# A change to a kernel

A Trainium2 kernel in Tile for eight cores. Each change is traced through the code before it is run; then its result is given, and at the end why.

## The inputs

From the reference program:

~~~python
D_MODEL = 2048
BATCH = 1
SEQ = 512
DEPTH = 1
D_MIX = D_MODEL
D_LRU = D_MIX // 2
N_LRU_BLOCKS = 16
LRU_BLOCK = D_LRU // N_LRU_BLOCKS
CONV_WIDTH = 4
LRU_C = 8.0
D_ATT = D_MIX - D_LRU
ATT_HEAD_DIM = 128
N_ATT_HEADS = D_ATT // ATT_HEAD_DIM
Q_BLOCK = 128
D_FF = 4 * D_MODEL
N_MOD = 6
EPS = 1e-6
D_IN_PROJ = 2 * D_LRU + 3 * D_ATT + N_ATT_HEADS
kernel_name = "hymba_rglru_fox_sandwich_adaln"
_drawn_inputs = setup_float32
def setup_float32(seed: int = 0) -> dict:
    key = jax.random.key(0)
    ks = jax.random.split(key, 24)
    L, D = DEPTH, D_MODEL
    nrm = jax.random.normal
    def gain(k, n):
        return 1.0 + 0.05 * nrm(k, (L, n), jnp.float32)
    a0 = jax.random.uniform(ks[12], (L, D_LRU), jnp.float32, minval=0.9, maxval=0.999)
    return {
        "x": nrm(ks[0], (BATCH, SEQ, D), jnp.float32),
        "c": nrm(ks[1], (BATCH, D), jnp.float32),
        "w_ada": 0.5 * nrm(ks[2], (L, D, N_MOD * D), jnp.float32) * D ** -0.5,
        "b_ada": 0.01 * nrm(ks[3], (L, N_MOD * D), jnp.float32),
        "g_pre_mix": gain(ks[4], D),
        "g_post_mix": gain(ks[5], D),
        "g_pre_mlp": gain(ks[6], D),
        "g_post_mlp": gain(ks[7], D),
        "w_in": nrm(ks[8], (L, D, D_IN_PROJ), jnp.float32) * D ** -0.5,
        "conv_w": nrm(ks[9], (L, CONV_WIDTH, D_LRU), jnp.float32) * CONV_WIDTH ** -0.5,
        "conv_b": 0.01 * nrm(ks[10], (L, D_LRU), jnp.float32),
        "w_rg": nrm(ks[11], (L, N_LRU_BLOCKS, LRU_BLOCK, LRU_BLOCK), jnp.float32) * LRU_BLOCK ** -0.5,
        "b_rg": 0.01 * nrm(ks[13], (L, D_LRU), jnp.float32),
        "w_ig": nrm(ks[14], (L, N_LRU_BLOCKS, LRU_BLOCK, LRU_BLOCK), jnp.float32) * LRU_BLOCK ** -0.5,
        "b_ig": 0.01 * nrm(ks[15], (L, D_LRU), jnp.float32),
        "lru_lambda": jnp.log(a0) - jnp.log1p(-a0),
        "b_forget": jax.random.uniform(ks[16], (L, N_ATT_HEADS), jnp.float32, minval=1.0, maxval=4.0),
        "g_lru_out": gain(ks[17], D_LRU),
        "g_att_out": gain(ks[18], D_ATT),
        "w_out": nrm(ks[19], (L, D_MIX, D), jnp.float32) * D_MIX ** -0.5,
        "w_ff1": nrm(ks[20], (L, D, D_FF), jnp.float32) * D ** -0.5,
        "w_ff2": nrm(ks[21], (L, D_FF, D), jnp.float32) * D_FF ** -0.5,
    }
def setup_float32(seed=0):
    import zlib
    import numpy as np
    out = dict(_drawn_inputs(seed))
    spreads = {}
    factors = {'b_ada': 3.546,
     'g_pre_mix': 3.179,
     'g_post_mix': 3.594,
     'g_pre_mlp': 3.634,
     'g_post_mlp': 3.89,
     'conv_b': 8.0,
     'b_rg': 57.955,
     'b_ig': 48.554,
     'g_lru_out': 5.506,
     'g_att_out': 5.555}
    for name, (base, spread) in spreads.items():
        noise = np.random.default_rng([zlib.crc32(name.encode()), seed]).standard_normal(out[name].shape)
        drawn = base * np.exp(spread * noise) if base else spread * noise
        out[name] = __import__('jax').numpy.asarray(drawn.astype(out[name].dtype))
    for name, factor in factors.items():
        out[name] = (out[name] * factor).astype(out[name].dtype)
    return out
def setup_inputs():
    return {k: jnp.asarray(v).astype(jnp.bfloat16) for k, v in setup_float32(0).items()}
~~~

## The kernel

This version passes the check below. Parts that the changes do not touch are left out, as marked.

~~~python
import random
import numpy as np
import ml_dtypes
from concourse import mybir
import concourse.bass as bass
AF = mybir.ActivationFunctionType
ALU = mybir.AluOpType
BF = mybir.dt.bfloat16
F32 = mybir.dt.float32
AX = ("core_a", "core_b", "hbm")
NBF = ml_dtypes.bfloat16
EPS = 1e-6
D = 2048
AXX = mybir.AxisListType.X
def input_shard_spec():
    ch = (None, AX)
    return {
        "conv_w": (None, None, AX),
        "conv_b": ch, "b_rg": ch, "b_ig": ch, "lru_lambda": ch,
        "g_lru_out": ch, "g_att_out": ch,
        "w_rg": (None, AX, None, None), "w_ig": (None, AX, None, None),
        "c": (None, AX), "w_ada": (None, AX, None),
        "w_ff1": (None, None, AX), "w_ff2": (None, AX, None),
    }
def _consts():
    p = np.arange(128)
    ident = np.eye(128, dtype=np.float32)
    mask = np.where(p[None, :] > p[:, None], -1e30, 0.0).astype(np.float32)
    sel = np.zeros((128, 64), np.float32)
    sel[p, p % 16] = 1.0
    sel[p, 48 + p % 16] = 1.0
    ones = np.ones((128, 1), np.float32)
    upper = (p[:, None] <= p[None, 0:64]).astype(np.float32)
    gsel = (p[:, None] % 16 == p[None, :] % 16).astype(np.float32)
    return np.concatenate([ident, mask, sel, ones, upper, gsel], axis=1).astype(NBF)
LOOK = 0.4
TRIES = 150
SPREAD = 1.0
FILL = 0.43
TICK = 4.096
SHIFT = 9.57 % TICK
NEED = 1.9
HEAD = 14.0
WARM = (4.0, 95.0)
class _Sched:
    def __init__(self, nbanks):
        self.ops, self.nbanks = [], nbanks
    def op(self, eng, dur, fn, r=(), w=(), lat=0.0, alloc=None, pr=0.0, hard=False, dma=0.0, depth=0, cw=1.0):
        self.ops.append(dict(eng=eng, dur=dur if isinstance(dur, tuple) else (dur,) * len(eng), fn=fn, r=list(r), w=list(w), lat=lat, alloc=alloc, pr=pr, hard=hard, dma=dma, depth=depth, cw=cw, i=len(self.ops)))
    def run(self, banks, keep_warm):
        ops = self.ops
        lw, rd = {}, {}
        for o in ops:
            preds = {}
            for k in o["r"]:
                if k in lw:
                    preds[lw[k]] = None if k[0] == "@" else True
            for k in o["w"]:
                if k in lw and k[0] != "@":
                    preds[lw[k]] = True
                for q in rd.get(k, ()):
                    preds.setdefault(q, False)
            preds.pop(o["i"], None)
            for k in o["r"]:
                rd.setdefault(k, []).append(o["i"])
            for k in o["w"]:
                lw[k] = o["i"]
                rd[k] = []
            o["preds"] = preds
            o["succs"] = []
            o["psk"] = [k[1] for k in o["r"] if k[0] == "ps" and o["eng"] in ("A", "V", "AV")]
        lastS = None
        for o in ops:
            if o["eng"] == "S":
                if lastS is not None:
                    o["preds"].setdefault(lastS, None)
                lastS = o["i"]
        for o in ops:
            for p in o["preds"]:
                ops[p]["succs"].append(o["i"])
        users = {}
        for o in ops:
            for k in set(o["r"]) | set(o["w"]):
                if isinstance(k, tuple) and k[0] == "ps":
                    users.setdefault(k[1], set()).add(o["i"])
        hop = self.hop
        for o in reversed(ops):
            o["bl"] = min(o["dur"]) + o["lat"] + max([max(0.0, hop(o, ops[q])) + ops[q]["bl"] for q in o["succs"] if ops[q]["eng"] != "S" or o["eng"] == "S" or ops[q]["hard"]] or [0.0])
        best = None
        for seed in range(TRIES):
            r = self.attempt(seed, users)
            if r and (best is None or r[0] < best[0]):
                best = r
        _, order, bank_of = best
        self.B = {n: banks[b] for n, b in bank_of.items()}
        for o, e, st, fill in order:
            o["e"], o["st"] = e, st
            if fill:
                keep_warm(banks[fill[0]], fill[1])
            o["fn"](e) if len(o["eng"]) > 1 else o["fn"]()
    @staticmethod
    def hop(p, o):
        t = o["preds"][p["i"]]
        if t is None:
            return -p["lat"]
        if p["eng"] == "S":
            return 0.05
        return (0.25 if p["eng"] == "P" and o["eng"] != "P" else 0.0 if p["eng"] == "P" else 0.1)
    def attempt(self, seed, users):
# ... lines 110 to 113 left out
        free = {e: 0.0 for e in "PAVGS"}
        dma_free, sems = 0.0, []
        bank_free = [0.0] * self.nbanks
        bank_owner = [None] * self.nbanks
# ... lines 118 to 125 left out
        for o in ops:
            o["pl"] = o["bl"] + o["pr"] + (rng.gauss(0.0, SPREAD) if seed else 0.0)
        avail = [o for o in ops if not o["preds"]]
        for o in avail:
            o["rt"] = 0.0
        order = []
        while avail:
            best = None
            hi = {}
            for o in avail:
                for e in o["eng"]:
                    hi.setdefault(e, []).append((max(free[e], o["rt"]), o["pl"]))
            for o in avail:
                for n, e in enumerate(o["eng"]):
                    st = max(free[e], o["rt"])
                    if o["depth"] and len(sems) >= o["depth"]:
                        st = max(st, sems[-o["depth"]])
                    if len(o["eng"]) == 1:
                        for h, hb in hi[e]:
                            if hb > o["pl"] + 1.0 and st < h < st + LOOK and st + o["dur"][n] > h + 0.1:
                                st = h
# ... lines 147 to 187 left out
            if e == "S" and o["depth"]:
# ... lines 189 to 191 left out
                o["end"] = dma_free + 0.92
                sems.append(o["end"])
            elif e == "G" and o["dma"]:
                ds = max(st + 1.15, dma_free)
# ... lines 196 to 219 left out
def kernel(tc, ins, outs):
    nc = tc.nc
    v, s, g, te, sp = nc.vector, nc.scalar, nc.gpsimd, nc.tensor, nc.sync
    G8 = [list(range(8))]
    out = outs[0]
    cbn = _consts()
    cb_d = nc.inline_tensor(cbn, name="const_bf")
    Q = _Sched(8)
    op = Q.op
    B = lambda n: Q.B[n]
    ps = lambda n: ("ps", n)
    def mm(n):
        return max(0.03, n * 0.000512)
    def da(n, psum=False, ptr=0):
        return n / 1200 + (0.05 if psum else 0.093) + 0.093 * ptr
    def dv(n, x=1, ptr=0):
        return n / 960 / x + 0.065 + 0.059 * ptr
    def act_set(i):
        s.add_instruction(mybir.InstLoadActFuncSet(name=nc.get_next_instruction_name(), act_func_set_id=i, ins=[], outs=[]))
    def dep(a, b):
        tc.add_manual_dep(a.ins, b.ins.name, mybir.DependencyInfo(mybir.DependencyClass.Sync, mybir.DependencyReason.DATA), reason="load pacing")
    wq = []
    def wload(o, i, depth=4):
        d = sp.dma_start(out=o, in_=i)
        if len(wq) >= depth:
            dep(d, wq[-depth])
        wq.append(d)
        return d
    with tc.sbuf_pool(name="sb", bufs=1) as pool, tc.psum_pool(name="ps", bufs=1) as psum, tc.manual_schedule():
        T = {}
        shapes = {}
        def sb(shape, dt, name, tag=None):
            return pool.tile(shape, dt, name=name, tag=tag or name, bufs=1)
        def lazy(name, shape, dt, tag):
            shapes[name] = (shape, dt, tag)
        def L(name):
            if name not in T:
                sh, dt, tag = shapes[name]
                T[name] = pool.tile(sh, dt, name=name, tag=tag, bufs=1)
            return T[name]
        banks = [psum.tile([128, 512], F32, name=f"bank{i}", tag=f"bank{i}") for i in range(8)]
# ... lines 261 to 291 left out
        def wload_on(q, o, i, depth=4):
            d = q.dma_start(out=o, in_=i)
            if len(wq) >= depth:
                dep(d, wq[-depth])
            wq.append(d)
            return d
# ... lines 298 to 305 left out
        ident, mask, sel, onescol = cb[:, 0:128], cb[:, 128:256], cb[:, 256:320], cb[:, 320:321]
# ... lines 307 to 334 left out
        LAT = 1.9
        def ada_load(dst, c0, col, n, fake=0, depth=4):
            for i in range(n):
                op("S", 0.8, depth=depth, fn=(lambda: None) if i < fake else lambda i=i: wload(L(dst)[:, :, col + 512 * i:col + 512 * i + 512], wada[:, :, c0 + 512 * i:c0 + 512 * i + 512], depth), w=[(dst, col // 512 + i)], lat=LAT)
        def win_load(dst, sec, key, depth=4, ks=(0, 4, 8, 12), gate=None, gkey=None):
            for k in ks:
                def f(k=k):
                    d = wload((L("wv")[:, k:k + 4, 0:128] if dst is None else win[:, dst, k:k + 4, :]), wi[:, k:k + 4, sec, bass.ds(pid, 1), :].rearrange("p k r c -> p k (r c)"), depth)
                    if gate and k == ks[0]:
                        dep(d, T[gate])
                op("S", 0.73, depth=depth, fn=f, r=[gkey] if gkey and k == ks[0] else [], w=[(key, k)], lat=LAT)
# ... lines 346 to 359 left out
            win_load(3, 3, "wk")
            win_load(2, 2, "wq")
            xr8 = ins["x"][0].rearrange("(t r i) (g c) -> r i g t c", t=4, r=8, g=8)
            def xrow(j):
                sp.dma_start(out=xres[16 * j:16 * j + 16, :, :], in_=xr8[bass.ds(pid, 1), :, j].rearrange("r i t c -> (r i) t c"))
            def mixed(i):
                if i < 4:
                    wload(L("ada2")[:, :, 512 * i:512 * i + 512], wada[:, :, 4096 + 512 * i:4608 + 512 * i])
                else:
                    h, n = divmod(i - 4, 2)
                    wload(wout[:, h, 1024 * n:1024 * n + 1024], wo[:, h, bass.ds(pid, 1), 1024 * n:1024 * n + 1024].rearrange("p r n -> p (r n)"))
                xrow(i)
            for i in range(8):
                op("S", 0.89, depth=4, fn=lambda i=i: mixed(i), w=[("ada2", i) if i < 4 else ("wo", (i - 4) // 2, i % 2), ("xres", i)], lat=LAT)
            ada_load("ada2", 6144, 2048, 8)
        ss = sb([64, 2], F32, "ss")
        rstd = sb([64, 1], F32, "rstd")
        cs = sb([128, 2], F32, "cs")
        cact = sb([128, 2], BF, "cact")
        dgr = sb([64, 64], BF, "dgr")
        def x_stat():
            xr = lambda a, b: xown[:, 0, a:b]
            op("A", da(1024) + 0.09, lambda: s.activation(snd[0][0:64, 0:1152], xr(0, 1152), AF.Square, accum_out=ss[:, 0:1]), r=["x"], w=["ss0", "jk0"])
            def st():
                v.tensor_tensor_reduce(snd[1][0:64, 0:896], xr(1152, 2048), xr(1152, 2048), 1.0, 0.0, ALU.mult, ALU.add, ss[:, 1:2])
                v.tensor_scalar(ss[:, 1:2], ss[:, 1:2], 1.0 / D, EPS, ALU.mult, ALU.add)
            op("V", dv(1024) + 0.1, st, r=["x"], w=["ss1", "jk1"])
            def rs():
                s.activation(rstd[:], ss[:, 0:1], AF.Ln, scale=1.0 / D, bias=ss[:, 1:2])
                s.activation(rstd[:], rstd[:], AF.Exp, scale=-0.5)
            op("A", 0.5, rs, r=["ss0", "ss1", "tbl"], w=["rstd"])
            op("V", 0.15, lambda: v.tensor_scalar(dgr[:], ident[0:64, 0:64], rstd[:], None, ALU.mult), r=["rstd", "cb"], w=["dgr"])
            for c in range(4):
                def tr(c=c):
                    for i in range(4):
                        k = 4 * c + i
                        te.matmul(B(f"tp{c}")[:, i * 64:i * 64 + 64], xown[:, 0, k * 128:(k + 1) * 128], dgr[:], start=True, stop=True)
                op("P", 4 * 0.06, tr, r=["dgr", "x", "big1"], w=[ps(f"tp{c}")], alloc=f"tp{c}")
                op("AV", (da(256, True), dv(256)), lambda e, c=c: (s.copy if e == "A" else v.tensor_copy)(hloc[:, 4 * c:4 * c + 4, :], B(f"tp{c}")[:, 0:256].rearrange("p (k n) -> p k n", k=4)), r=[ps(f"tp{c}"), "big1"], w=[("hl", c)])
        def TS(t):
            return slice(t * 128, (t + 1) * 128)
        def silu():
            s.activation(cs[:], craw[:], AF.Exp, scale=-1.0)
        op("A", 0.11, silu, w=["cs0"], lat=3.0)
        def silu2():
            v.tensor_scalar(cs[:], cs[:], 1.0, None, ALU.add)
            v.reciprocal(cs[:], cs[:])
            v.tensor_tensor(cact[:], craw[:], cs[:], ALU.mult)
        op("V", 0.4, silu2, r=["cs0"], w=["cact"])
        x_stat()
        op("G", 2.0, lambda: None, w=["bfg"], lat=1.9)
        op("G", 4.0, lambda: None, w=["prow2", "prow1"], lat=3.0)
        pc = sb([128, 64], F32, "pc")
        b8 = sb([128, 96], F32, "b8")
        op("P", 0.1, lambda: te.transpose(B("bT")[:].bitcast(BF)[:, 0:96], brow[:], ident[0:96, 0:96]), r=["prow1"], w=[ps("bT")], alloc="bT")
        op("V", 0.2, lambda: v.tensor_scalar(b8[:], B("bT")[:].bitcast(BF)[:, 0:96], 0.125, None, ALU.mult), r=[ps("bT")], w=["b8"])
        for z in range(2):
            zs = slice(32 * z, 32 * z + 32)
            op("P", 0.1, lambda z=z, zs=zs: te.transpose(B(f"pT{z}")[:].bitcast(BF)[:, 0:32], prow[zs, :], ident[zs, zs]), r=["prow2" if z else "prow1"], w=[ps(f"pT{z}")], alloc=f"pT{z}")
            op("V", 0.13, lambda z=z, zs=zs: v.tensor_copy(pc[:, zs], B(f"pT{z}")[:].bitcast(BF)[:, 0:32]), r=[ps(f"pT{z}")], w=["pc1" if z == 0 else "pc"])
        gmix, gpre2, cw, cbias = pc[:, 0:16], pc[:, 42:58], pc[:, 32:36], pc[:, 36:37]
        lam, glru, gatt = pc[:, 39:40], pc[:, 40:41], pc[:, 41:42]
        def dmas1():
            g.tensor_copy(tri[:], cb[0:64, 321:385])
            g.memset(cf[:, 0:128], 1.0)
            g.tensor_copy(cf[:, 128:256], cb[:, 385:513])
            g.tensor_copy(cf[:, 256:384], cb[:, 0:128])
            for i, n in enumerate(["w_rg", "w_ig"]):
                for b in range(2):
                    g.dma_start(out=wgate[64 * b:64 * b + 64, i, 64 * b:64 * b + 64], in_=ins[n][0, b])
            for i, n in enumerate(["g_post_mix", "g_post_mlp"]):
                g.dma_start(out=gp16[:, i, :], in_=ins[n][0].rearrange("(k p) -> k p", p=128))
        spt = sb([128, 4], F32, "spt")
        n4 = sb([128, 3], F32, "n4")
        hb = sb([128, 2], F32, "hb")
        dg = sb([128, 4, 128], BF, "dg")
        def sp1():
            s.activation(spt[:, 0:1], lam, AF.Abs)
            s.activation(spt[:, 0:1], spt[:, 0:1], AF.Exp, scale=-1.0)
            s.activation(spt[:, 0:1], spt[:, 0:1], AF.Ln, bias=1.0)
        op("A", 0.6, sp1, r=["pc", "tbl"], w=["spt"])
        def sp2():
            v.tensor_scalar(spt[:, 1:2], lam, -1.0, 0.0, ALU.mult, ALU.max)
            v.tensor_tensor(spt[:, 0:1], spt[:, 0:1], spt[:, 1:2], ALU.add)
            v.tensor_scalar(n4[:, 0:1], spt[:, 0:1], -4.0, None, ALU.mult)
            v.tensor_scalar(n4[:, 1:2], spt[:, 0:1], -8.0, None, ALU.mult)
            T["n4"] = v.tensor_scalar(n4[:, 2:3], spt[:, 0:1], 4.0, None, ALU.mult)
        op("V", 0.45, sp2, r=["spt"], w=["n4"])
        def dgs():
            v.tensor_scalar(hb[:], pc[:, 37:39], 0.5, None, ALU.mult)
            for j in range(4):
                v.tensor_scalar(dg[:, j, :], ident, cw[:, j:j + 1], None, ALU.mult)
        op("V", 0.75, dgs, r=["pc"], w=["dg"])
        all_shared = [mod1[:], mod2[:], st_l[:], *[a[:] for a in st_a], *[a[:] for a in rs1], *[a[:] for a in hrow], *[a[:] for a in modg], lfr[:], h2T[:]]
        with tc.collective(replica_groups=G8, shared_outs=all_shared, sems=34) as cc:
            sems = list(cc.sems)
            def bcast(pairs, acquire, **kw):
                sem = sems.pop(0)
                inc = 0
                for o, i in pairs:
                    inc += cc.remote_dma_broadcast_einops(o, i, remote_sem=sem, **kw)
                cc.wait_inc(sem, inc, acquire=acquire)
            def mod_cols(w, wcol, ncols, bcol, name, after=(), pr=0.0):
                nm = "mp" + name
                m = sb([128, ncols], F32, "mine" + name)
                for c in range(0, ncols, 4):
                    def f(c=c):
                        for i in range(c, c + 4):
                            for k in range(2):
                                te.matmul(B(nm)[:, i:i + 1], L(w)[:, k, (wcol + i) * 128:(wcol + i + 1) * 128], cact[:, k:k + 1], start=k == 0, stop=k == 1)
                    op("P", 8 * 0.03, cw=0.02, fn=f, r=["cact", (w, (wcol + c) // 4), "rd" + w] + list(after), w=[ps(nm)], alloc=nm if c == 0 else None, pr=pr)
                op("V", 0.1, lambda: v.tensor_tensor(m[:], B(nm)[:, 0:ncols], b8[:, bcol:bcol + ncols], ALU.add), r=[ps(nm), "b8"], w=["m" + name])
                return m
            sc1 = sb([128, 16], F32, "sc1")
            sh1 = sb([128, 16], F32, "sh1")
            wsh = sb([128, 16, 8], F32, "wsh")
            shw = sb([128, 8], F32, "shw")
            wfs = early[:, 6272:6400].rearrange("p (k c) -> p k c", k=16)
            m1 = mod_cols("ada1", 0, 32, 0, "1")
            op("G", 0.1, lambda: bcast([(mod1[:], m1[:])], [mod1[:]], repeat="R p c -> S p R c"), r=["m1"], w=["mod1", "@m1"], lat=2.2)
            def f():
                v.tensor_reduce(sc1[:], mod1[:, :, 16:32].rearrange("p r c -> p c r"), AXX, ALU.add)
                v.scalar_tensor_tensor(sc1[:], sc1[:], 1.0, gmix, ALU.add, ALU.mult)
                T["sc1"] = v.tensor_reduce(sh1[:], mod1[:, :, 0:16].rearrange("p r c -> p c r"), AXX, ALU.add)
            op("V", 0.6, f, r=["mod1", "pc1"], w=["sc1"])
            gate_t = sb([1, 2], F32, "gate_t")
            def send(c, after=None):
                def f():
                    if after:
                        dep(g.memset(gate_t[:], 0.0), T[after])
                    bcast([(hTc[c], hloc[:, 4 * c:4 * c + 4, :].rearrange("p k n -> p (k n)"))], [hTc[c]], repeat="R p f -> S p R f")
                key = [] if after is None else ["sc1" if after == "sc1" else ("hm", int(after[2:]))]
                op("G", 0.1, f, r=[("hl", c), "big1", "@h"] + (["@m1"] if c >= NC0 else []) + key, w=[("ha", c), "@h"], lat=2.95, dma=1.46)
            def modulate(k0, k1):
                for k in range(k0, k1):
                    def f(e, k=k):
                        ap = hk(k, 0, 512)
                        if e == "A":
                            i_ = s.activation(ap, ap, AF.Identity, scale=sc1[:, k:k + 1], bias=sh1[:, k:k + 1])
                        else:
                            i_ = (v if e == "V" else g).tensor_scalar(ap, ap, sc1[:, k:k + 1], sh1[:, k:k + 1], ALU.mult, ALU.add)
                        T[f"hm{k}"] = i_
                    op("AV", (da(512, False, 2), dv(512, 4, 2)), f, r=["sc1", ("ha", k // 4)], w=[("hm", k)])
            def hk(k, a, b):
                return hTc[k // 4][:, a // 64:b // 64, 64 * (k % 4):64 * (k % 4) + 64]
            def proj(sec, a, b, name, wkey):
                for kb in range(0, 16, 4):
                    def f(kb=kb):
                        for k in range(kb, kb + 4):
                            te.matmul(B(name)[:, 0:b - a], L("wv")[:, k, :] if sec is None else win[:, sec, k, :], hk(k, a, b), start=k == 0, stop=k == 15)
                    op("P", 4 * mm(b - a), f, r=[(wkey, kb), "hTr"] + [("hm", k) for k in range(kb, kb + 4)] + (["rdwv"] if sec is None else []), w=[ps(name)], alloc=name if kb == 0 else None)
            def evict(dst, src, r, w, n=512):
                op("AV", (da(n, True), dv(n)), lambda e: (s.copy if e == "A" else v.tensor_copy)(dst(), src()), r=r, w=w)
            H = [slice(0, 256), slice(256, 512)]
            xcb = sb([128, 512], BF, "xcb")
            lr = lambda i, sl: L("lru")[:, i, sl]
            def lru_conv(h):
                up, xp = "up", f"xp{h}"
                evict(lambda: upad[:, 4 + 256 * h:260 + 256 * h], lambda: B(up)[:, H[h]], [ps(up)], [("upad", h)], 256)
                def f():
                    for j in range(4):
                        te.matmul(B(xp)[:, 0:256], dg[:, j, :], upad[:, 1 + j + 256 * h:257 + j + 256 * h], start=j == 0, stop=j == 3)
                op("P", 4 * mm(256), f, r=["dg", ("upad", h)] + ([("upad", 0)] if h else []), w=[ps(xp)], alloc=xp)
                op("A", da(256, True, 1), lambda: s.activation(xcb[:, H[h]], B(xp)[:, 0:256], AF.Identity, bias=cbias), r=[ps(xp), "pc"], w=[("xcb", h)])
            def lru_gates():
                for i in range(2):
                    op("P", mm(512), lambda i=i: te.matmul(B(f"gt{i}")[:], wgate[:, i, :], xcb[:], start=True, stop=True), r=["wgate", ("xcb", 0), ("xcb", 1)], w=[ps(f"gt{i}")], alloc=f"gt{i}")
                    op("A", da(512, True, 1), lambda i=i: s.activation(lr(i, F_), B(f"gt{i}")[:], AF.Tanh, scale=0.5, bias=hb[:, i:i + 1]), r=[ps(f"gt{i}"), "dg", "tbl", "rdada1"], w=lk(i))
                op("A", da(512, False, 2), lambda: s.activation(lr(2, F_), lr(0, F_), AF.Exp, scale=n4[:, 0:1], bias=n4[:, 0:1]), r=lk(0) + ["n4"], w=lk(2))
                op("A", da(512, False, 2), lambda: s.activation(lr(3, F_), lr(0, F_), AF.Exp, scale=n4[:, 1:2], bias=n4[:, 1:2]), r=lk(0) + ["n4"], w=lk(3))
                op("A", da(512, False, 2), lambda: s.activation(lr(4, F_), lr(0, F_), AF.Tanh, scale=n4[:, 2:3], bias=n4[:, 2:3]), r=lk(0) + ["n4", "tbl"], w=lk(4))
                def f2():
                    v.tensor_scalar(lr(3, F_), lr(3, F_), 1.0, None, ALU.add)
                    v.scalar_tensor_tensor(lr(4, F_), lr(4, F_), 1e-18, lr(3, F_), ALU.max, ALU.mult)
                op("V", 0.9, f2, r=lk(3), w=lk(4) + lk(3))
                op("V", dv(512), lambda: v.scalar_tensor_tensor(lr(1, F_), lr(1, F_), 1.0, xcb[:], ALU.add, ALU.mult), r=[("xcb", 0), ("xcb", 1)], w=lk(1))
            send(0)
            send(1)
            send(2, "sc1")
            modulate(0, 8)
            send(3, "hm3")
            modulate(8, 16)
            late_loads()
            op("G", 3.5, dmas1, r=["prow2", "big1", "@h", "cbr"], w=["cf", "wgate", "gp16"], lat=2.0)
            def f():
                v.tensor_tensor(wfs[:], wf[:], sc1[:].unsqueeze(2).to_broadcast([128, 16, 8]), ALU.mult)
                v.tensor_tensor(wsh[:], wf[:], sh1[:].unsqueeze(2).to_broadcast([128, 16, 8]), ALU.mult)
                v.tensor_reduce(shw[:], wsh[:].rearrange("p k c -> p c k"), AXX, ALU.add)
            op("V", 0.7, f, r=["sc1", "wf", "big1"], w=["shw", "wfs"])
# ... lines 549 to 551 left out
            def f():
                for k in range(16):
                    te.matmul(B("fl")[0:64, 0:8], hloc[:, k, :], wfs[:, k, :], start=k == 0, stop=False)
                te.matmul(B("fl")[0:64, 0:8], ones[:, 0:64], shw[:], start=False, stop=True)
            op("P", 0.6, cw=0.25, fn=f, r=["bfg", "big1", "wfs", "shw", "cf"] + [("hl", c) for c in range(4)], w=[ps("fl")], alloc="fl")
            op("V", 0.15, lambda: v.tensor_tensor(zf[:], B("fl")[0:64, 0:8], bfg[:], ALU.add), r=[ps("fl")], w=["zf"])
            def f():
                s.activation(lf[:], zf[:], AF.Abs)
                s.activation(lf[:], lf[:], AF.Exp, scale=-1.0)
                s.activation(lf[:], lf[:], AF.Ln, bias=1.0)
# ... lines 562 to 566 left out
            def f():
                v.memset(fpre[:], 0.0)
                for u in range(7):
                    v.tensor_tensor(fpre[:, u + 1:u + 2], fpre[:, u:u + 1], lfr[:, u:u + 1], ALU.add)
# ... lines 571 to 577 left out
            F_ = slice(0, 512)
# ... lines 579 to 581 left out
            F_ = slice(0, 512)
# ... lines 583 to 590 left out
            def f():
                for t in range(4):
                    te.transpose(B("vt")[:].bitcast(BF)[:, TS(t)], vT[:, TS(t)], ident)
            op("P", 4 * mm(128), f, r=["vT", "big1"], w=[ps("vt")], alloc="vt")
# ... lines 595 to 597 left out
            def f():
                te.matmul(B("nfp")[:], ones[0:64, :], fR.rearrange("p u j -> p (u j)"), start=True, stop=True)
            op("P", 4 * mm(512), cw=0.5, fn=f, r=["fR", "cf", "big1"], w=[ps("nfp")], alloc="nfp")
# ... lines 601 to 605 left out
            def f():
                s.activation(lr(4, F_), lr(4, F_), AF.Ln, scale=0.25)
                s.activation(lr(4, F_), lr(4, F_), AF.Exp, scale=0.5)
# ... lines 609 to 613 left out
            op("P", mm(512), lambda: te.matmul(B("slp")[0:1, :], onescol, sql[:], start=True, stop=True), r=["sql"] + [("sqa", b) for b in range(4)], w=[ps("slp")], alloc="slp")
# ... lines 615 to 627 left out
            rt = lambda: L("post")[:, 2048:3072].rearrange("p (h c) -> p h c", h=2)
            x2 = lambda: L("post")[:, 0:1024].rearrange("p (t c) -> p t c", t=4)
            fT = lambda: L("post")[:, 2048:4096].bitcast(BF).rearrange("p (f c) -> p f c", f=8)
            postdep = lk(0) + lk(1) + lk(2) + lk(3) + lk(4) + ["gq", "g2"]
            def attn(b):
                n = 128 * (b + 1)
                z = b % 2
                proj(2, 128 * b, 128 * b + 128, f"qp{b}", "wq")
                op("A", da(128, True), lambda: s.activation(qT[:, TS(b)], B(f"qp{b}")[:, 0:128], AF.Copy, scale=float(128 ** -0.5)), r=[ps(f"qp{b}")], w=[("qT", b)])
                def f():
                    S = B(f"S{b}")
                    te.matmul(S[:, 0:n], qT[:, TS(b)], kT[:, 0:n], start=True, stop=False)
                    te.matmul(S[:, n - 128:n], ident, mask, start=False, stop=True)
                op("P", mm(n) + mm(128), f, r=[("qT", b), "kT"], w=[ps(f"S{b}")], alloc=f"S{b}")
                op("V", dv(n), lambda: v.tensor_tensor_reduce(Lb[z][:, 0:n], B(f"S{b}")[:, 0:n], nF()[:, 0:n], -1.0, 1e30, ALU.add, ALU.min, mx[:, b, 0:1]), r=[ps(f"S{b}"), "nF"], w=[("L", z), ("mx", b)])
                op("A", da(n, False, 2), lambda: s.activation(Pb[z][:, 0:n], Lb[z][:, 0:n], AF.Exp, scale=-1.0, bias=mx[:, b, 0:1], accum_out=mx[:, b, 1:2]), r=[("L", z)], w=[("P", z), ("mx", b)])
                def f():
                    v.reciprocal(mx[:, b, 2:3], mx[:, b, 1:2])
                    v.tensor_scalar(Pb[z][:, 0:n], Pb[z][:, 0:n], mx[:, b, 2:3], None, ALU.mult)
                op("V", 0.2 + dv(n, 4, 1), f, w=[("P", z), ("mx", b)])
                def f():
                    for i in range(b + 1):
                        te.transpose(B(f"pt{b}")[:].bitcast(BF)[:, TS(i)], Pb[z][:, TS(i)], ident)
                op("P", (b + 1) * mm(128), f, r=[("P", z)], w=[ps(f"pt{b}")], alloc=f"pt{b}")
                op("AV", (da(n, True), dv(n, 2)), lambda e: (s.copy if e == "A" else v.tensor_copy)(PTb[z][:, 0:n], B(f"pt{b}")[:].bitcast(BF)[:, 0:n]), r=[ps(f"pt{b}")], w=[("PT", z)] + ([("upad", 0), ("upad", 1)] if z else []))
                def f():
                    for i in range(b + 1):
                        te.matmul(B(f"yp{b}")[:, 0:128], vS[:, i, :], PTb[z][:, TS(i)], start=i == 0, stop=i == b)
                op("P", (b + 1) * mm(128), f, r=[("PT", z)] + [("vS", i) for i in range(b + 1)], w=[ps(f"yp{b}")], alloc=f"yp{b}")
                op("A", da(128, True), lambda: s.activation(sqa[:, TS(b)], B(f"yp{b}")[:, 0:128], AF.Square), r=[ps(f"yp{b}")], w=[("sqa", b)])
                op("V", dv(128), lambda: v.tensor_copy(ya[:, TS(b)], B(f"yp{b}")[:, 0:128]), r=[ps(f"yp{b}")], w=[("ya", b)])
                op("P", mm(128), lambda: te.matmul(B(f"sap{b}")[0:1, 0:128], onescol, sqa[:, TS(b)], start=True, stop=True), r=[("sqa", b)], w=[ps(f"sap{b}")], alloc=f"sap{b}")
                op("AV", (da(128, True), dv(128)), lambda e: (s.copy if e == "A" else v.tensor_copy)(sar(TS(b)), B(f"sap{b}")[0:1, 0:128]), r=[ps(f"sap{b}"), "st_l"], w=[("sar", b)])
                op("G", 0.1, lambda: bcast([(st_a[b][:], sar(TS(b)))], [st_a[b][:]], repeat="R i f -> S (R i) f"), r=[("sar", b)], w=[("st_a", b)], lat=2.2)
            def norm_half(h, nm, st, src, sl, r, w):
                n = sl.stop - sl.start
                gn = [glru, gatt][h]
                op("P", mm(n), cw=0.06, fn=lambda: te.matmul(B(nm)[:, 0:n], ones8[:], st, start=True, stop=True), r=[r[0]], w=[ps(nm)], alloc=nm)
                def f():
                    s.activation(rt()[:, h, sl], B(nm)[:, 0:n], AF.Ln, scale=1.0 / 1024, bias=eps[:])
                    s.activation(rt()[:, h, sl], rt()[:, h, sl], AF.Exp, scale=-0.5)
                op("A", da(n, True, 1) + da(n) + 0.15, f, r=[ps(nm), "tbl"] , w=postdep + ["rt" + nm] if nm == "rl" else ["rt" + nm])
                op("V", dv(n), lambda: v.scalar_tensor_tensor(yn[:, h, sl], src[:, sl], gn, rt()[:, h, sl], ALU.mult, ALU.mult), r=["rt" + nm, r[1], "pc"], w=[w])
            norm_half(0, "rl", st_l[:], yl, F_, ["st_l", "yl"], "yn0")
            op("V", 0.0, lambda: None, r=["yn0"], w=["postok"])
            e16 = sb([16, 2, 128], BF, "e16")
            op("V", 0.6, lambda: v.tensor_copy(e16[:].rearrange("p q (j i) -> p q j i", j=8), identf[0:16, 0:16].rearrange("p (j q) -> p q j", q=2).unsqueeze(3).to_broadcast([16, 2, 8, 16])), r=["cf"], w=["e16"])
            gtile = [sb([128, 256], F32, f"gt{i}") for i in range(2)]
            def gate_row(wcol, bcol, i, name, after=(), pr=0.0):
                m = mod_cols("ada2", wcol, 16, bcol, name, after, pr)
                gc = sb([128, 16], F32, "gc" + name)
                op("G", 0.1, lambda: bcast([(modg[i][:], m[:])], [modg[i][:]], repeat="R p c -> S p R c"), r=["m" + name], w=["modg" + name], lat=20.0 if i else 2.6)
                op("V", 0.25, lambda: v.tensor_reduce(gc[:], modg[i][:].rearrange("p r c -> p c r"), AXX, ALU.add), r=["modg" + name], w=["gc" + name])
                op("P", 0.2, lambda: te.transpose(B("mt" + name)[0:16, 0:128], gc[:], identf), r=["gc" + name, "cf"], w=[ps("mt" + name)], alloc="mt" + name, pr=pr)
                op("V", 0.2, lambda: v.tensor_tensor(grow[:], B("mt" + name)[0:16, 0:128], gp16[:, i, :], ALU.mult), r=[ps("mt" + name), "gp16"], w=["grow"])
                def f():
                    for q in range(2):
                        te.matmul(B("gr" + name)[:, TS(q)], e16[:, q, :], grow[:], start=True, stop=True)
                op("P", 0.15, cw=0.12, fn=f, r=["grow", "e16"], w=[ps("gr" + name)], alloc="gr" + name, pr=pr)
                op("V", dv(256), lambda: v.tensor_copy(gtile[i][:], B("gr" + name)[:, 0:256]), r=[ps("gr" + name)], w=["G" + name])
            gate_row(0, 32, 0, "g1")
            m2 = mod_cols("ada2", 16, 32, 48, "2")
            op("G", 0.1, lambda: bcast([(mod2[:], m2[:])], [mod2[:]], repeat="R p c -> S p R c"), r=["m2"], w=["mod2"], lat=2.5)
            mo2 = sb([128, 32], F32, "mo2")
            op("V", 0.4, lambda: v.tensor_reduce(mo2[:], mod2[:].rearrange("p r c -> p c r"), AXX, ALU.add), r=["mod2"], w=["mo2"])
            op("V", 0.1, lambda: v.scalar_tensor_tensor(mo2[:, 16:32], mo2[:, 16:32], 1.0, gpre2, ALU.add, ALU.mult), r=["pc"], w=["mo2"])
            def wout_tile(t):
                z = t % 2
                for n in range(4):
                    nm = f"po{t}{n}"
                    ns = slice(512 * n, 512 * n + 512)
                    def f(n=n, nm=nm, ns=ns):
                        for h in range(2):
                            te.matmul(B(nm)[:], yn[:, h, TS(t)], wout[:, h, ns], start=h == 0, stop=h == 1)
                    op("P", 2 * mm(512), f, r=["yn0", ("yn1", t), ("wo", 0, n // 2), ("wo", 1, n // 2)], w=[ps(nm)], alloc=nm)
                    op("AV", (da(512, True), dv(512)), lambda e, nm=nm, ns=ns: (s.copy if e == "A" else v.tensor_copy)(snd[z][:, ns], B(nm)[:]), r=[ps(nm), "jk0", "jk1"], w=[("snd", z, n)])
                op("G", 0.1, lambda: bcast([(rs1[t][:], snd[z][:])], [rs1[t][:]], rearrange="R (S i) f -> S (R i) f"), r=[("snd", z, n) for n in range(4)], w=[("rs", t)], lat=2.95, dma=1.46)
            jk = xcb
            stt = sb([128, 16], F32, "stt")
            jv = sb([128, 256], F32, "jv")
            jh = sb([128, 256], BF, "jh")
            rr = sb([128, 16], F32, "rr")
            def row_rstd(nm, col, pr=0.0):
                op("P", 0.15, cw=0.0, fn=lambda: te.matmul(B(nm)[:, 0:1], gsel, stt[:, col:col + 1], start=True, stop=True), r=[("stt", col), "cf"], w=[ps(nm)], alloc=nm, pr=pr)
                def f():
                    s.activation(rr[:, col:col + 1], B(nm)[:, 0:1], AF.Ln, scale=1.0 / D, bias=eps[:])
                    s.activation(rr[:, col:col + 1], rr[:, col:col + 1], AF.Exp, scale=-0.5)
                op("A", 0.45, f, r=[ps(nm), "tbl"], w=[("rr", col)], pr=pr)
            def reduce_rows(t, col, nm, pr=0.0):
                def f(parts):
                    for j, h in parts:
                        te.matmul(B(nm)[32 * j:32 * j + 32, 0:256], sel[:, 32 * h:32 * h + 32], rs1[t][:, 512 * j + 256 * h:512 * j + 256 * h + 256], start=h == 0, stop=h == 1, tile_position=(0, 32 * j))
                parts = [(j, h) for j in range(4) for h in range(2)]
                if col == 11:
                    op("P", 0.3, lambda: f(parts[:6]), r=[("rs", t)], w=[ps(nm)], alloc=nm, pr=pr)
                    op("P", 0.1, lambda: f(parts[6:]), r=[("rs", t, 1792)], w=[ps(nm)], pr=pr)
                else:
                    op("P", 0.37, lambda: f(parts), r=[("rs", t)], w=[ps(nm)], alloc=nm, pr=pr)
                op("A", da(256, True, 1), lambda: s.activation(jk[:, 0:256], B(nm)[:, 0:256], AF.Square, accum_out=stt[:, col:col + 1]), r=[ps(nm)], w=[("stt", col), "jk", ("xcb", 0), ("xcb", 1)], pr=pr)
                row_rstd(f"rs{col}", col, pr)
            def post_tile(t):
                Y = f"Y{t}"
                reduce_rows(t, t, Y, 50.0 * (t > 0))
                op("V", dv(256), lambda: v.tensor_tensor(x2()[:, t, :], B(Y)[:, 0:256], gtile[0][:], ALU.mult), r=[ps(Y), ("stt", t), "Gg1", "postok"], w=[("x2", t)])
                op("V", dv(256) + 0.06, lambda: v.scalar_tensor_tensor(x2()[:, t, :], x2()[:, t, :], rr[:, t:t + 1], xres[:, t, :], ALU.mult, ALU.add), r=[("rr", t)] + [("xres", j) for j in range(8)], w=[("x2", t)])
                op("A", da(256, False, 1), lambda: s.activation(jk[:, 0:256], x2()[:, t, :], AF.Square, accum_out=stt[:, 4 + t:5 + t]), r=[("x2", t)], w=[("stt", 4 + t), "jk", ("xcb", 0), ("xcb", 1)])
                row_rstd(f"r2{t}", 4 + t, 50.0 * (t > 0))
                op("A", da(256, False, 1), lambda: s.activation(jh[:], x2()[:, t, :], AF.Copy, scale=rr[:, 4 + t:5 + t]), r=[("x2", t), ("rr", 4 + t)], w=["jh"], pr=50.0 * (t > 0))
                nm = f"tq{t}"
                def f():
                    for h in range(2):
                        te.transpose(B(nm)[:].bitcast(BF)[:, TS(h)], jh[:, TS(h)], ident)
                op("P", 2 * mm(128), f, r=["jh"], w=[ps(nm)], alloc=nm, pr=50.0 * (t > 0))
                def f():
                    m2c = lambda a: mo2[:, a:a + 16].rearrange("p (g h) -> p g h", h=2).unsqueeze(3).to_broadcast([128, 8, 2, 16])
                    j4 = lambda ap: ap.rearrange("p (g h i) -> p g h i", g=8, h=2)
                    v.tensor_tensor(j4(jv[:]), B(nm)[:].bitcast(BF)[:, 0:256].rearrange("p (h g i) -> p g h i", h=2, g=8), m2c(16), ALU.mult)
                    T[f"hb2_{t}"] = v.tensor_tensor(j4(hb2[t][:]), j4(jv[:]), m2c(0), ALU.add)
                op("V", 2 * dv(256), f, r=[ps(nm), "mo2"], w=[("hb2", t), "jv"], pr=50.0 * (t > 0))
                op("G", 0.1, lambda: bcast([(hrow[t][:].rearrange("p (r f) -> p r f", r=8), hb2[t][:])], [hrow[t][:]], repeat="R p f -> S p R f"), r=[("hb2", t)], w=[("hrow", t)], lat=2.95, dma=1.46)
            op("V", 0.0, lambda: None, w=["rdwv", "wv_done"])
            for t in range(4):
                attn(t)
                norm_half(1, f"ra{t}", st_a[t][:], ya, TS(t), [("st_a", t), ("ya", t)], ("yn1", t))
                wout_tile(t)
                post_tile(t)
            op("V", 0.0, lambda: None, w=["big1", "b1free"])
            for c in range(4):
                for k in range(0, 16, 4):
                    op("S", 0.79, depth=2, fn=lambda c=c, k=k: wload(L("w1")[:, k:k + 4, c * 256:(c + 1) * 256], w1d[:, k:k + 4, c * 256:(c + 1) * 256], depth=2), r=["b1free"], w=[("w1", c, k)], lat=LAT)
            ada_load("ada2", 10240, 6144, 4, depth=2)
            h2 = [h[:].rearrange("p (r k i) -> p k r i", r=8, k=16) for h in hrow]
            rlt = dg[:].rearrange("p (a b) c -> p a (b c)", a=2)
            def ff1(t, c):
                nm = f"fz{t}{c}"
                w1 = lambda: L("w1")
                for i in range(2):
                    def f(i=i):
                        ff = 2 * c + i
                        for k in range(16):
                            te.matmul(B(nm)[:, TS(i)], w1()[:, k, ff * 128:(ff + 1) * 128], h2[t][:, k, :, :], start=k == 0, stop=k == 15)
                    op("P", 16 * mm(128), f, r=[("w1", c, k) for k in range(0, 16, 4)] + [("hrow", t)], w=[ps(nm), "peseq"], alloc=nm if i == 0 else None)
                fz = lambda: B(nm)[:, 0:256].rearrange("p (f c) -> p f c", f=2)
                dst = lambda: fT()[:, 2 * c:2 * c + 2, TS(t)]
                z = c % 2
                tmp = rlt[:, z, :].rearrange("p (f c) -> p f c", f=2)
                op("AV", (da(256, True), dv(256)), lambda e: s.activation(tmp, fz(), AF.Relu) if e == "A" else v.tensor_scalar(tmp, fz(), 0.0, None, ALU.max), r=[ps(nm)], w=[("rlt", z)])
                op("V", dv(256, 2), lambda: v.tensor_tensor(dst(), tmp, tmp, ALU.mult), r=[("rlt", z), "rtfree"], w=[("fT", t, c)])
            def late_w2():
                op("V", 0.0, lambda: None, r=[("fT", 0, 3)], w=["g2go"])
                gate_row(48, 80, 1, "g2", ["g2go"], 100.0)
                op("V", 0.0, lambda: None, w=["rdada2", "b2free"])
                def w2load(f_):
                    d = wload(L("w2")[:, f_, :], w2d[:, f_, :], depth=3)
                    if f_ == 0:
                        dep(d, T["hb2_3"])
                for f_ in range(8):
                    op("S", 1.6, depth=3, fn=lambda f_=f_: w2load(f_), r=["b2free", ("hb2", 3)], w=[("w2", f_)], lat=LAT, hard=True)
            op("V", 0.0, lambda: None, r=[("yn1", t) for t in range(4)], w=["rtfree"])
            for t in range(4):
                for c in range(4):
                    ff1(t, c)
                if t == 1:
                    late_w2()
            def ff2(t):
                z = t % 2
                cuts = [(0, 512), (512, 1024), (1024, 1536)] + ([(1536, 1792), (1792, 2048)] if t == 3 else [(1536, 2048)])
                for lo, hi in cuts:
                    nm = f"pz{t}{lo}"
                    ns = slice(lo, hi)
                    wd = hi - lo
                    for q in (0, 4):
                        def f(q=q, nm=nm, ns=ns, wd=wd):
                            for ff in range(q, q + 4):
                                te.matmul(B(nm)[:, 0:wd], fT()[:, ff, TS(t)], L("w2")[:, ff, ns], start=ff == 0, stop=ff == 7)
                        op("P", 4 * mm(wd), f, r=[("w2", ff) for ff in range(q, q + 4)] + [("fT", t, c) for c in range(4)], w=[ps(nm), "peseq"], alloc=nm if q == 0 else None)
                    op("AV", (da(wd, True), dv(wd)), lambda e, nm=nm, ns=ns, wd=wd: (s.copy if e == "A" else v.tensor_copy)(snd[z][:, ns], B(nm)[:, 0:wd]), r=[ps(nm)], w=[("snd", z, lo)] if lo == 1792 else [("snd", z, lo // 512)])
                for lo, hi in ([(0, 1792), (1792, 2048)] if t == 3 else [(0, 2048)]):
                    cs_ = slice(lo, hi)
                    op("G", 0.1, lambda cs_=cs_: bcast([(rs1[t][:, cs_], snd[z][:, cs_])], [rs1[t][:, cs_]], rearrange="R (S i) f -> S (R i) f"), r=[("snd", z, lo)] if hi - lo == 256 else [("snd", z, n) for n in range(lo // 512, -(-hi // 512))], w=[("rs", t, lo), "@rs"] + ([("rs", t)] if lo == 0 else []), lat=2.95 if t < 3 else 2.6, dma=0.365 * (hi - lo) / 512)
            def ff2_post(t):
                z = t % 2
                Y = f"Z{t}"
                reduce_rows(t, 8 + t, Y, 100.0)
                op("V", dv(256), lambda: v.tensor_tensor(Lb[z][:, 0:256], B(Y)[:, 0:256], gtile[1][:], ALU.mult), r=[ps(Y), ("stt", 8 + t), "Gg2"], w=[("L", z)], pr=100.0)
                op("V", dv(256) + 0.06, lambda: v.scalar_tensor_tensor(hb2[t][:], Lb[z][:, 0:256], rr[:, 8 + t:9 + t], x2()[:, t, :], ALU.mult, ALU.add), r=[("rr", 8 + t), ("L", z), ("x2", t)], w=[("of", t), ("hb2", t)], pr=100.0)
                for g0, gn in ([(0, 2), (2, 2), (4, 2), (6, 2)] if t == 3 else []):
                    hs = slice(256 * g0, 256 * (g0 + gn))
                    op("G", 0.1, lambda g0=g0, gn=gn, hs=hs: bcast([(hrow[t][:, hs].rearrange("p (g c) -> p g c", g=gn), hb2[t][16 * g0:16 * (g0 + gn), :].rearrange_multi_partition("(g i) c -> g i c", g=gn))], [hrow[t][:, hs]], repeat="R g i c -> S (R i) g c"), r=[("of", t)], w=[("hrow", t, g0)], lat=2.3, dma=0.183 * gn)
                    op("S", 0.2 * gn, lambda hs=hs: sp.dma_start(out=out[0, t * 128:(t + 1) * 128, hs], in_=hrow[t][:, hs]), r=[("hrow", t, g0)], w=[("out", t, g0)], lat=1.9)
                if t == 3:
                    return
                op("G", 0.1, lambda: bcast([(hrow[t][:].rearrange("p (g c) -> p g c", g=8), hb2[t][:].rearrange_multi_partition("(g i) c -> g i c", g=8))], [hrow[t][:]], repeat="R g i c -> S (R i) g c"), r=[("of", t)], w=[("hrow", t)], lat=2.95, dma=1.46)
                op("S", 1.6, lambda: sp.dma_start(out=out[0, t * 128:(t + 1) * 128, :], in_=hrow[t][:]), r=[("hrow", t)], w=[("out", t)], lat=1.9)
            for t in range(4):
                ff2(t)
                if t:
                    ff2_post(t - 1)
            ff2_post(3)
            fr = ident.unsqueeze(1).to_broadcast([128, 4, 128])
            def keep_warm(bank, cols):
                while cols >= 128:
                    n = min(4, cols // 128)
                    te.matmul(bank[:, 0:128 * n], ident, fr[:, 0:n, :], start=True, stop=True)
                    cols -= 128 * n
            Q.run(banks, keep_warm)
~~~

## The check

Each version is built for the chip and then run in the instruction-level simulator with its race detector on. The run must end, and the outputs must be finite and agree with the reference within bounds. A version can fail by a data race, a semaphore race, a deadlock, NaN or inf, wrong values, a read of memory that it has not written, or a refusal by the build. The simulator fills memory that was never written with NaN and refuses most reads of bytes that still belong to an earlier tile. Tile gives a tile its slot at its first write; tiles of one tag take their slots in the order in which the code first writes them, while other ready work may be reordered; a deadlock over slots is found when the kernel is built. The race detector takes semaphore waits and drains, with what follows from them, as order. Queue order serves between TensorE's matmuls and transposes, except in the row-tile case below; on another engine it does not order a compute instruction's write after an earlier compute instruction's read, whatever the distance. It also counts as data races, when nothing orders them, two engines on one PSUM bank and 32-partition quadrant, reads included; two matmuls from different row tiles of one tiling mode into one bank and quadrant; and two Pool instructions in which different Q7 cores both read or both write the same 16 partitions, the cores being counted from each operand's start partition. A wait on an engine's compute instruction covers its earlier compute instructions. Most reads of SBUF or PSUM bytes last written under another tensor's name are refused, padding included.

## Change 1, to the kernel above

~~~diff
--- before.py
+++ after.py
@@ -451,7 +451,7 @@
                 v.tensor_scalar(dg[:, j, :], ident, cw[:, j:j + 1], None, ALU.mult)
         op("V", 0.75, dgs, r=["pc"], w=["dg"])
         all_shared = [mod1[:], mod2[:], st_l[:], *[a[:] for a in st_a], *[a[:] for a in rs1], *[a[:] for a in hrow], *[a[:] for a in modg], lfr[:], h2T[:]]
-        with tc.collective(replica_groups=G8, shared_outs=all_shared, sems=34) as cc:
+        with tc.collective(replica_groups=G8, shared_outs=all_shared, sems=35) as cc:
             sems = list(cc.sems)
             def bcast(pairs, acquire, **kw):
                 sem = sems.pop(0)
@@ -719,8 +719,8 @@
                         te.matmul(B(nm)[32 * j:32 * j + 32, 0:256], sel[:, 32 * h:32 * h + 32], rs1[t][:, 512 * j + 256 * h:512 * j + 256 * h + 256], start=h == 0, stop=h == 1, tile_position=(0, 32 * j))
                 parts = [(j, h) for j in range(4) for h in range(2)]
                 if col == 11:
-                    op("P", 0.3, lambda: f(parts[:6]), r=[("rs", t)], w=[ps(nm)], alloc=nm, pr=pr)
-                    op("P", 0.1, lambda: f(parts[6:]), r=[("rs", t, 1792)], w=[ps(nm)], pr=pr)
+                    op("P", 0.2, lambda: f(parts[:4]), r=[("rs", t)], w=[ps(nm)], alloc=nm, pr=pr)
+                    op("P", 0.2, lambda: f(parts[4:]), r=[("rs", t), ("rs", t, 1024), ("rs", t, 1792)], w=[ps(nm)], pr=pr)
                 else:
                     op("P", 0.37, lambda: f(parts), r=[("rs", t)], w=[ps(nm)], alloc=nm, pr=pr)
                 op("A", da(256, True, 1), lambda: s.activation(jk[:, 0:256], B(nm)[:, 0:256], AF.Square, accum_out=stt[:, col:col + 1]), r=[ps(nm)], w=[("stt", col), "jk", ("xcb", 0), ("xcb", 1)], pr=pr)
@@ -802,7 +802,7 @@
                                 te.matmul(B(nm)[:, 0:wd], fT()[:, ff, TS(t)], L("w2")[:, ff, ns], start=ff == 0, stop=ff == 7)
                         op("P", 4 * mm(wd), f, r=[("w2", ff) for ff in range(q, q + 4)] + [("fT", t, c) for c in range(4)], w=[ps(nm), "peseq"], alloc=nm if q == 0 else None)
                     op("AV", (da(wd, True), dv(wd)), lambda e, nm=nm, ns=ns, wd=wd: (s.copy if e == "A" else v.tensor_copy)(snd[z][:, ns], B(nm)[:, 0:wd]), r=[ps(nm)], w=[("snd", z, lo)] if lo == 1792 else [("snd", z, lo // 512)])
-                for lo, hi in ([(0, 1792), (1792, 2048)] if t == 3 else [(0, 2048)]):
+                for lo, hi in ([(0, 1024), (1024, 1792), (1792, 2048)] if t == 3 else [(0, 2048)]):
                     cs_ = slice(lo, hi)
                     op("G", 0.1, lambda cs_=cs_: bcast([(rs1[t][:, cs_], snd[z][:, cs_])], [rs1[t][:, cs_]], rearrange="R (S i) f -> S (R i) f"), r=[("snd", z, lo)] if hi - lo == 256 else [("snd", z, n) for n in range(lo // 512, -(-hi // 512))], w=[("rs", t, lo), "@rs"] + ([("rs", t)] if lo == 0 else []), lat=2.95 if t < 3 else 2.6, dma=0.365 * (hi - lo) / 512)
             def ff2_post(t):
~~~

### Trace

1. Hunks in order.
 - `sems=34` becomes `sems=35`: the size of the list that `sems.pop(0)` draws on.
 - In `reduce_rows`, only for `col == 11` (t=3, bank `Z3`): the first PE op takes `parts[:4]` instead of `parts[:6]`; the second takes `parts[4:]` and lists `("rs", t)`, `("rs", t, 1024)` and `("rs", t, 1792)`.
 - In `ff2(3)`: the broadcast of columns 0–1791 is cut into 0–1023 and 1024–1791; 1792–2047 stays. It touches `snd[1]`, `rs1[3]` and one more semaphore.

2. Does 35 match the pops? Each `bcast` pops one. Visible calls: `mod1` 1, `send` 4, `st_a` 4, `modg` 2, `mod2` 1, first-round `rs1` 4, `post_tile` `hrow` 4. Before the change, `ff2` had 1+1+1+2 = 5 and `ff2_post` 3+4 = 7, which makes 32. `lfr` and `st_l` stand in `all_shared` with their sends in left-out lines; one each gives 34, the old constant. Now `ff2` has 6, so 35. The list runs out exactly at the last pop, and no semaphore serves two transfers.

3. Do the three sends read finished columns of `snd[1]`? The cuts for t=3 are (0,512), (512,1024), (1024,1536), (1536,1792), (1792,2048). Evictions write `("snd",1,0)`, `1`, `2`, `3` and `("snd",1,1792)`.
 - lo=0, hi=1024: `range(0, 2)`, keys 0 and 1, columns 0–1023.
 - lo=1024, hi=1792: -(-1792//512) = 4, so `range(2, 4)`, keys 2 and 3, columns 1024–1791. Width 768 does not take the 256 branch.
 - lo=1792: width 256, key `("snd",1,1792)`.
 Every source column has its writer as a predecessor. `cs_` is a default argument, so each lambda keeps its own slice.

4. Which keys announce arrival? The `lo == 0` send writes `("rs",3,0)` and `("rs",3)`; the new one writes `("rs",3,1024)`; the last writes `("rs",3,1792)`. `"@rs"` is only written and adds no predecessor, since the scheduler skips `"@"` keys there. The G order of the three may therefore vary, but they touch disjoint columns and have separate semaphores. The emission order is one program for all cores, so popped semaphores agree between them.

5. Does each matmul read only arrived columns? The slice is 512j+256h, width 256. `parts[:4]` is (0,0),(0,1),(1,0),(1,1): columns 0, 256, 512, 768, ending at 1023. It waits for `("rs",3)`, exactly 0–1023. `parts[4:]` is (2,0),(2,1),(3,0),(3,1): columns 1024–2047. It lists both later sends. Leaving out `("rs", t, 1024)` would have exposed columns 1024–1791; it is there. The predecessor relation also puts the `acquire` of each slice before the reads in emission order.

6. Does the cut break a PSUM accumulation group? Each j writes partitions 32j–32j+31 of bank `Z3`, with `start` at h=0 and `stop` at h=1. The cut falls between j=1 and j=2, so no pair is divided. The Trainium skill (PSUM) states that groups in different quadrants of one bank are independent. All tiles are at row 0, so row tiles do not differ. The bank is allocated by the first op and used by the second; both carry `ps(nm)`, so the second has the first as a predecessor, and the Square read follows the second.

7. Can the new send overwrite `rs1[3]` while first-round data is still read, there or on a peer? It does not write `("rs",3)`, so the scheduler's key gives no such edge. The chain exists elsewhere: keys 2 and 3 come from `ff2(3)`, which needs `("fT",3,c)`, which needs `("hrow",3)` from every core. Each core sends that after `hb2[3]`, computed from its own reduction of `rs1[3]`. So every peer's old read precedes the send.

8. Could `snd[1]` be overwritten under the t=1 transfer? Evictions of keys 0–3 wait for its reader. Key 1792 has no earlier reader of that name, but its matmuls follow those of key 3's cut through `peseq`, and the t=1 send precedes key 3's rewriting only by its own edge. That gap concerns columns 1792–2047, whose line is unchanged; ff2(2) lies between on PE, leaving the send far earlier in the model.

9. Operand legality: 1024 and 768 divide by nothing in the pattern `R (S i) f -> S (R i) f`, since f passes through; row structure is as for 1792. No tile grows. `attempt` is partly left out; a different seed may win, but any order it emits keeps the listed predecessors.

10. Weighing: the riskiest new access is the read of columns 1024–1791 by `parts[4:]`, closed by `r=[("rs", t), ("rs", t, 1024), ("rs", t, 1792)]`. The semaphore count, keys and quadrants agree, and the only residue is a shifted schedule. The forecast is that the version passes.

Verdict before the run: it passes the check (chance of passing: 88 in 100).

### Result

The version passed the check.

## Why change 1 passed

A near version failed with a data race:

~~~text
concourse.bass_interp.WorkerRaceCondition: Worker process crashed during simulation: 1 (exit code 1), 2 (exit code 1), 3 (exit code 1), 4 (exit code 1), 5 (exit code 1), 8 (exit code 1)
Worker 1 raised bass_rust.RaceCondition: Multi-core race on rs1_3_121: prior op issued by core 0, current op issued by core 7 (detected on core 0)
WRITE(rs1_3_121) without proper synchronization with prior op READ(rs1_3_121) which is core 0 PE instruction #2387, but this WRITE is only synchronized with core 0 PE instructions through #2336.
[cut]
~~~

From that version to this one:

~~~diff
--- before.py
+++ after.py
@@ -720,6 +720,6 @@
                 parts = [(j, h) for j in range(4) for h in range(2)]
                 if col == 11:
-                    op("P", 0.3, lambda: f(parts[:6]), r=[("rs", t)], w=[ps(nm)], alloc=nm, pr=pr)
-                    op("P", 0.1, lambda: f(parts[6:]), r=[("rs", t), ("rs", t, 1024), ("rs", t, 1792)], w=[ps(nm)], pr=pr)
+                    op("P", 0.2, lambda: f(parts[:4]), r=[("rs", t)], w=[ps(nm)], alloc=nm, pr=pr)
+                    op("P", 0.2, lambda: f(parts[4:]), r=[("rs", t), ("rs", t, 1024), ("rs", t, 1792)], w=[ps(nm)], pr=pr)
                 else:
                     op("P", 0.37, lambda: f(parts), r=[("rs", t)], w=[ps(nm)], alloc=nm, pr=pr)
~~~

The easiest break was the PE read of columns 1024–1535 of `rs1[3]`. After the cut, the key `("rs", 3)` stands only for columns 0–1023; 1024–1791 come with the send that writes `("rs", t, 1024)`. `cc.wait_inc` holds no engine by itself here: of the reads and writes of the buffer in `acquire`, only those that this core issues after it wait for the count. A reduction emitted before that send therefore has no wait on the slice, and a peer's push may land under it.

The new lines agree with this. `parts[:4]` is j=0 and 1, columns 0–1023, after `r=[("rs", t)]`. `parts[4:]`, columns 1024–2047, lists `("rs", t, 1024)` and `("rs", t, 1792)`, so both sends are emitted first.

The near version kept `parts[:6]`, columns 0–1535, with only `r=[("rs", t)]`. The scheduler could place it before the second send. The message fits: core 7's WRITE to `rs1_3_121` is ordered with core 0's PE only through #2336, and the READ is #2387. Likely that READ is a j=2 matmul; the message names no columns. In the kernel before the change, `(0, 1792)` under `("rs", t)` covered all six parts. The rule comes from the code's keys and the settled effect of `wait_inc`; the message confirms the unordered pair.

On a chip. No chip run of this version is shown, and a pass in the simulator leaves that open.

The trace in hindsight. The forecast was right, and step 5 decided it: it matched `parts[:4]` and `parts[4:]` to their slices and named the exposed columns 1024–1791.

Recounted: 20 broadcasts before `ff2`, then 5 and 7, make 32 visible in the old kernel; the new one has 33. Step 2 reaches 35 by assuming one left-out send each for `lfr` and `st_l`, a guess; the pass shows only that the pops did not exceed 35.

Step 8 left open the eviction under `("snd", 1, 1792)` against the t=1 send. The result settles it for the schedule that ran, not for other emission orders (not run). Step 9 rests partly on the left-out lines of `attempt`.

To carry over. When one broadcast is cut into several with their own scheduler keys, recompute the columns each reader touches and check that, for every piece it reads, it lists the key or has a predecessor that lists it, because of this core's reads and writes of the buffer `acquire` holds only those emitted after that piece's `wait_inc`.
